# A change to a kernel

A Trainium2 kernel in Tile for eight cores. Each change is traced through the code before it is run; then its result is given, and at the end why.

## The inputs

From the reference program:

~~~python
D_MODEL = 1024
BATCH = 1
SEQ = 512
DEPTH = 2
CONV_WIDTH = 512
CONV_KSIZE = 3
ATTN_HEADS = 8
HEAD_DIM = 64
ATTN_WIDTH = ATTN_HEADS * HEAD_DIM
IDX_HEADS = 8
IDX_DIM = 64
INDEX_TOPK = 256
Q_BLOCK = 128
ROPE_THETA = 10000.0
POOL_WINDOWS = (2, 4, 8, 16)
POOL_GROUPS = 4
POOL_WIDTH = 512
POOL_GROUP_DIM = POOL_WIDTH // POOL_GROUPS
N_BRANCHES = 3
RMS_EPS = 1e-6
IN_SPLITS = (CONV_WIDTH, CONV_WIDTH, CONV_WIDTH, CONV_WIDTH,
             ATTN_WIDTH, ATTN_WIDTH, ATTN_WIDTH, ATTN_WIDTH,
             IDX_HEADS * IDX_DIM, IDX_DIM, IDX_HEADS,
             POOL_WIDTH, POOL_WIDTH,
             N_BRANCHES * D_MODEL)
IN_WIDTH = 4 * CONV_WIDTH + 4 * ATTN_WIDTH + IDX_HEADS * IDX_DIM + IDX_DIM + IDX_HEADS + 2 * POOL_WIDTH + N_BRANCHES * D_MODEL
kernel_name = "hybrid_gated_conv_dsa_pool_trunk"
_drawn_inputs = setup_float32
def setup_float32(seed: int = 0) -> dict:
    key = jax.random.key(0)
    ks = jax.random.split(key, 13)
    f32 = jnp.float32
    L = DEPTH
    return {
        "x": jax.random.normal(ks[0], (BATCH, SEQ, D_MODEL), f32),
        "norm_g": 1.0 + 0.1 * jax.random.normal(ks[1], (L, D_MODEL), f32),
        "w_in": jax.random.normal(ks[2], (L, D_MODEL, IN_WIDTH), f32) * D_MODEL ** -0.5,
        "conv_w": jax.random.normal(ks[3], (L, CONV_KSIZE, CONV_WIDTH), f32) * CONV_KSIZE ** -0.5,
        "w_out_conv": jax.random.normal(ks[4], (L, CONV_WIDTH, D_MODEL), f32) * CONV_WIDTH ** -0.5,
        "q_norm_g": 1.0 + 0.1 * jax.random.normal(ks[5], (L, HEAD_DIM), f32),
        "k_norm_g": 1.0 + 0.1 * jax.random.normal(ks[6], (L, HEAD_DIM), f32),
        "w_out_attn": jax.random.normal(ks[7], (L, ATTN_WIDTH, D_MODEL), f32) * ATTN_WIDTH ** -0.5,
        "pool_w": jax.random.normal(ks[8], (L, POOL_GROUPS, POOL_GROUP_DIM, POOL_GROUP_DIM), f32) * POOL_GROUP_DIM ** -0.5,
        "pool_scale": 1.0 + 0.1 * jax.random.normal(ks[9], (L, POOL_WIDTH), f32),
        "w_out_pool": jax.random.normal(ks[10], (L, POOL_WIDTH, D_MODEL), f32) * POOL_WIDTH ** -0.5,
        "w_o": jax.random.normal(ks[11], (L, D_MODEL, D_MODEL), f32) * D_MODEL ** -0.5,
    }
def setup_float32(seed=0):
    import zlib
    import numpy as np
    out = dict(_drawn_inputs(seed))
    spreads = {}
    factors = {'q_norm_g': 6.33, 'k_norm_g': 7.092}
    for name, (base, spread) in spreads.items():
        noise = np.random.default_rng([zlib.crc32(name.encode()), seed]).standard_normal(out[name].shape)
        drawn = base * np.exp(spread * noise) if base else spread * noise
        out[name] = __import__('jax').numpy.asarray(drawn.astype(out[name].dtype))
    for name, factor in factors.items():
        out[name] = (out[name] * factor).astype(out[name].dtype)
    return out
def setup_inputs():
    return {k: jnp.asarray(v).astype(jnp.bfloat16) for k, v in setup_float32(0).items()}
~~~

## The kernel

This version passes the check below. Parts that the changes do not touch are left out, as marked.

~~~python
from contextlib import nullcontext
import math
import numpy as np
import ml_dtypes
from concourse import mybir
import concourse.bass as bass
A = mybir.AluOpType
F = mybir.ActivationFunctionType
X = mybir.AxisListType
bf = mybir.dt.bfloat16
f16 = mybir.dt.float16
f32 = mybir.dt.float32
f8 = mybir.dt.float16
G = [list(range(8))]
NEG = -1e30
def input_shard_spec():
    return {"x": (None, ("core_a", "core_b", "hbm"), None)}
def _tables():
    inv = 1.0 / (10000.0 ** (np.arange(0, 64, 2, dtype=np.float32) / np.float32(64)))
    ang = np.arange(512, dtype=np.float32)[:, None] * inv[None, :].astype(np.float32)
    c, s = np.cos(ang).T, np.sin(ang).T
    C = np.concatenate([c, c, c, c], 0).astype(np.float32)
    S = np.concatenate([-s, s, -s, s], 0).astype(np.float32)
# ... lines 24 to 42 left out
    core = np.concatenate([C.reshape(128, 8, 64).transpose(1, 0, 2), S.reshape(128, 8, 64).transpose(1, 0, 2), mask], 2)
    return np.ascontiguousarray(core).astype(np.float32), np.eye(128).astype(ml_dtypes.bfloat16), band, rope
def kernel(tc, ins, outs):
    nc = tc.nc
    out = outs[0]
    core, ident, band, rope = _tables()
# ... lines 49 to 54 left out
    with tc.sbuf_pool(name="cst", bufs=1) as K, tc.sbuf_pool(name="wts", bufs=1) as W, \
            tc.sbuf_pool(name="act", bufs=1) as P, tc.sbuf_pool(name="tmp", bufs=1) as T, \
            tc.psum_pool(name="psc", bufs=4) as QS, tc.psum_pool(name="ppj", bufs=4) as QP:
        def ld(shape, src, dt, name, pool=K):
            t = pool.tile(shape, dt, name=name)
            nc.sync.dma_start(out=t[:], in_=src)
            return t
        def exchange(dst, src, stream, behind=None, **pat):
            slots = 20 if not opened else 1
            opened.append(stream)
            with (tc.issue_after(behind.ins) if behind is not None else nullcontext()), tc.collective(replica_groups=G, shared_outs=[dst], sems=slots, stream=f"{stream}{len(opened)}") as cc:
                r = cc.sems[-1]
                inc = cc.remote_dma_broadcast_einops(dst, src, remote_sem=r, **pat)
                trig.append(cc.triggers[-1])
                return cc.wait_inc(r, inc, acquire=[dst])
        mhalf = K.tile([128, 8], f32, name="mhalf")
        nc.vector.memset(mhalf[:], -0.5)
        warmed = T.tile([128, 1], f32, name="warmed")
        nc.scalar.activation(out=warmed[:], in_=mhalf[:, 0:1], func=F.Square)
        hh = P.tile([128, 8, 64], f16, name="hh")
        nc.vector.memset(hh[:], 0.0)
        ones = K.tile([128, 1], f32, name="ones")
        nc.vector.memset(ones[:], 1.0)
        idb = K.tile([128, 128], bf, name="idb")
        nc.scalar.dma_start(out=idb[:], in_=dident[:, :])
        x_own = ld([64, 1024], ins["x"][0], bf, "x_own")
        stg0 = K.tile([16, 128], bf, name="stg0")
        nc.scalar.dma_start(out=stg0[:], in_=ins["norm_g"][:, :].rearrange("l (k p) -> (l k) p", p=128))
        pid_act = nc.scalar.partition_id()
        tb = K.tile([128, 384], f32, name="tb")
        nc.scalar.dma_start(out=tb[:], in_=dcore[bass.ds(pid_act, 1)].rearrange("a p f -> (a p) f"))
        Co, So, cmask = tb[:, 0:64], tb[:, 64:128], tb[:, 128:384]
        idt = K.tile([128, 128], f32, name="idt")
        nc.gpsimd.tensor_copy(idt[:], idb[:])
        permt = K.tile([128, 128], f32, name="permt")
        hv2 = lambda z: z.rearrange("p (g h d) -> p g h d", g=2, h=2)
        nc.gpsimd.tensor_copy(hv2(permt[:]), hv2(idt[:])[:, :, ::-1, :])
        selt = K.tile([64, 64], f16, name="selt")
        stg = K.tile([32, 128], bf, name="stg")
        gnb = K.tile([128, 2, 2, 64], bf, name="gnb")
        chain = []
        opened = []
        trig = []
        gate = [None]
        deep = [3]
        def stream(dst, src):
            depth = deep[0]
            d = nc.sync.dma_start(out=dst, in_=src)
            if len(chain) >= depth:
                after(d, chain[-depth])
            if gate[0] is not None:
                after(d, gate[0])
                gate[0] = None
            chain.append(d)
        def after(d, e):
            tc.add_manual_dep(d.ins, e.ins.name, mybir.DependencyInfo(mybir.DependencyClass.Sync, mybir.DependencyReason.DATA), reason="pace")
# ... lines 111 to 113 left out
        def load(l, *names):
            w, wi = wl[l], w_in[l]
            def piece(t, lo, start, n, k0=0, k1=8):
                src = wi[:, k0:k1, start:start + n] if isinstance(start, int) else wi[:, k0:k1, bass.ds(start, n)]
                stream(t[:, k0:k1, lo:lo + n], src)
            for nm in names:
                if nm == "idx":
                    w["ikw"] = W.tile([128, 8, 72], bf, name=f"wikw{l}")
                    w["idx"] = W.tile([128, 8, 512], bf, name=f"widx{l}", tag="widxA" if l == 0 else "widxB")
                    w["ikr"] = W.tile([128, 8, 2, 64], bf, name=f"wikr{l}", tag="wikr")
                    piece(w["ikw"], 0, 4608, 72)
                    for k in range(0, 8, 2):
                        piece(w["idx"], 0, 4096, 512, k, k + 2)
                elif nm in ("kq", "cA", "cB", "ag"):
                    w[nm] = W.tile([128, 8, 128], bf, name=f"w{nm}{l}")
                    for i, c in enumerate({"kq": (2560, 2048), "cA": (512, 0), "cB": (1024, 1536), "ag": (3584, 5192)}[nm]):
                        piece(w[nm], 64 * i, pid * 64 + c, 64)
                elif nm == "uv":
                    w["uv"] = W.tile([128, 8, 192], bf, name=f"wuv{l}")
                    piece(w["uv"], 0, grp * 128 + 4680, 128)
                    piece(w["uv"], 128, pid * 64 + 3072, 64)
                elif nm == "mg":
                    w["mg"] = W.tile([128, 8, 384], bf, name=f"wmg{l}")
                    for b in (0, 2, 1):
                        piece(w["mg"], 128 * b, pid * 128 + (5704 + 1024 * b), 128)
                elif nm == "pw":
                    w["pw"] = W.tile([128, 64], bf, name=f"wpw{l}")
                    stream(w["pw"][:], ins["pool_w"][l, bass.ds(grp, 1), :, bass.ds(half * 64, 64)].rearrange("g c d -> (g c) d"))
                else:
                    if nm in ("wo2", "oa2"):
                        src = ins[{"wo2": "w_o", "oa2": "w_out_attn"}[nm]][l].rearrange("(k p) n -> p k n", p=128)
                        for k in {"wo2": range(4, 8), "oa2": range(2, 4)}[nm]:
                            stream(w[nm[:2]][:, k], src[:, k])
                        continue
                    key = {"oc": "w_out_conv", "op": "w_out_pool", "oa": "w_out_attn", "wo": "w_o"}[nm]
                    n = 8 if nm == "wo" else 4
                    w[nm] = W.tile([128, n, 1024], bf, name=f"w{nm}")
                    src = ins[key][l].rearrange("(k p) n -> p k n", p=128)
                    for k in range(4):
                        stream(w[nm][:, k], src[:, k])
        def rotate(l):
            eng = nc.gpsimd if l else nc.vector
            src, dst = wl[l]["ikw"][:, :, 0:64], wl[l]["ikr"]
            eng.tensor_copy(dst[:, :, 0, :], src)
            eng.tensor_copy(dst[:, :, 1, :].rearrange("p k (h d) -> p k h d", h=2), src.rearrange("p k (h d) -> p k h d", h=2)[:, :, ::-1, :])
        deep[0] = 9
        load(0, "idx")
        load(0, "kq")
        ropet = K.tile([128, 2, 4, 64], f32, name="ropet")
        bandt = K.tile([128, 272], f16, name="bandt")
        def small_tables():
            stream(ropet[:], drope[:, :, :, :])
            for i, key in enumerate(("k_norm_g", "q_norm_g")):
                nc.sync.dma_start(out=gnb[:, :, i, :], in_=ins[key][:, :].unsqueeze(0).to_broadcast([128, 2, 64]))
            nc.sync.dma_start(out=stg[18:24, 0:64], in_=ins["conv_w"][:, :, bass.ds(pid * 64, 64)].rearrange("l j c -> (l j) c"))
            nc.sync.dma_start(out=stg[24:26, 64:128], in_=ins["pool_scale"][:, bass.ds(pid * 64, 64)])
            nc.sync.dma_start(out=bandt[:], in_=dband[bass.ds(pid, 1)].rearrange("a p f -> (a p) f"))
        jt = QS.tile([128, 512], f32, name="sc")
        def keep(n, pt):
            for _ in range(n):
                nc.tensor.matmul(pt[:], hh[:, 0:2, :].rearrange("p a b -> p (a b)"), hh[:].rearrange("p a b -> p (a b)"), start=True, stop=True)
        fl = lambda z: z.rearrange("p a b -> p (a b)")
        keep(6, jt)
        gt = K.tile([128, 32], f32, name="gt")
        pg = QP.tile([128, 16], bf, name="pj")
        nc.tensor.transpose(pg[:], stg0[:], idb[0:16, 0:16])
        nc.vector.tensor_copy(gt[:, 0:16], pg[:])
        xT = K.tile([128, 8, 64], f32, name="xT0")
        px = QP.tile([128, 8, 64], bf, name="pj")
        for k in range(8):
            nc.tensor.transpose(px[:, k, :], x_own[:, k * 128:(k + 1) * 128], idb[0:64, 0:64])
        id16 = K.tile([128, 128], f16, name="id16")
        nc.gpsimd.tensor_scalar(out=id16[:], in0=idt[:], scalar1=0.5, scalar2=None, op0=A.mult)
        id2 = K.tile([128, 128], f32, name="id2")
        nc.gpsimd.tensor_scalar(out=id2[:], in0=idt[:], scalar1=2.0, scalar2=None, op0=A.mult)
        nc.gpsimd.tensor_scalar(out=selt[:], in0=idt[0:64, 0:64], scalar1=1024.0, scalar2=None, op0=A.mult)
        nc.gpsimd.memset(stg[:], 0.0)
        idh = K.tile([128, 128], f16, name="idh")
        nc.gpsimd.tensor_copy(idh[:], idt[:])
        def tables0():
            pg2 = QP.tile([128, 32], bf, name="pj")
            nc.tensor.transpose(pg2[:], stg[:], idb[0:32, 0:32])
            nc.scalar.activation(out=gt[:, 16:32], in_=pg2[:, 16:32], func=F.Copy, scale=0.5)
            for i in range(6):
                nc.gpsimd.tensor_scalar(out=cdiag[:, i, :], in0=idt[0:64, 0:64], scalar1=gt[0:64, 18 + i:19 + i], scalar2=None, op0=A.mult)
        def tables(l):
            nc.gpsimd.tensor_scalar(out=gnb[:, l, 1, :], in0=gnb[:, l, 1, :], scalar1=0.125, scalar2=None, op0=A.mult)
            for i in range(2):
                nc.gpsimd.tensor_tensor(out=rg[:, l, 0, :, i, :], in0=ropet[:, 0], in1=gnb[:, l, i, :].unsqueeze(1).to_broadcast([128, 4, 64]), op=A.mult)
                gr = gnb[:, l, i, :].rearrange("p (h d) -> p h d", h=2)[:, ::-1, :]
                nc.gpsimd.tensor_tensor(out=rg[:, l, 1, :, i, :].rearrange("p b (h d) -> p b h d", h=2), in0=ropet[:, 1].rearrange("p b (h d) -> p b h d", h=2), in1=gr.unsqueeze(1).to_broadcast([128, 4, 2, 32]), op=A.mult)
        rg = K.tile([128, 2, 2, 4, 2, 64], f32, name="rg")
        cdiag = K.tile([64, 6, 64], f16, name="cdiag")
        def layer(l, xT):
            w = wl[l]
            last = l == 1
            xg = T.tile([128, 8, 64], f32, name="xg", tag="f", bufs=6)
            xh = P.tile([128, 8, 64], f16, name="xh")
            xl = P.tile([128, 8, 64], f16, name="xl")
            hs = [slice(0, 4), slice(4, 8)]
            gl = gt[:, l * 8:l * 8 + 8]
            ssum = T.tile([64, 1], f32, name="ssum")
            if last:
                sq = T.tile([128, 8, 64], f32, name="sq", tag="f", bufs=6)
                pst = QP.tile([64, 1], f32, name="pj")
                for h in hs:
                    nc.scalar.activation(out=sq[:, h], in_=xT[:, h], func=F.Square)
                jt = QS.tile([128, 512], f32, name="sc")
                keep(2, jt)
                for k in range(8):
                    nc.tensor.matmul(pst[:], sq[:, k, :], ones[:], start=k == 0, stop=k == 7)
                    if k == 3:
                        keep(1, jt)
            else:
                pst = ssum
                sq = T.tile([64, 1024], bf, name="sq", tag="f", bufs=6)
                nc.scalar.activation(out=sq[:], in_=x_own[:], func=F.Square, accum_out=ssum[:])
            ms = T.tile([64, 1], f32, name="ms")
            rs = T.tile([64, 1], f32, name="rs")
            def rstd():
                nc.vector.tensor_scalar(out=ms[:], in0=pst[:], scalar1=1.0 / 1024, scalar2=1e-6, op0=A.mult, op1=A.add)
                nc.gpsimd.tensor_tensor(out=rs[:], in0=ms[:], in1=mhalf[0:64, 0:1], op=A.pow)
            for h in hs:
                nc.vector.tensor_tensor(out=xg[:, h], in0=(xT if last else px)[:, h], in1=gl[:, h].unsqueeze(2).to_broadcast([128, 4, 64]), op=A.mult)
            for h in hs:
                nc.scalar.copy(out=xh[:, h], in_=xg[:, h])
            if not last:
                nc.scalar.copy(out=xT[:], in_=px[:])
                rotate(0)
                rstd()
            for h in hs:
                nc.vector.tensor_tensor(out=xl[:, h], in0=xg[:, h], in1=xh[:, h], op=A.subtract)
            if last:
                rstd()
            wx = w["idx"]
            pik = QP.tile([128, 64], f32, name="pj")
# ... lines 250 to 252 left out
            k1 = T.tile([64, 64], f32, name="k1")
            nc.vector.tensor_tensor(out=k1[:], in0=pik[0:64, :], in1=Co[0:64, :], op=A.mult)
            k2 = T.tile([64, 64], f32, name="k2")
            nc.vector.tensor_tensor(out=k2[:], in0=pik[64:128, :], in1=So[64:128, :], op=A.mult)
            nc.vector.tensor_tensor(out=k1[:], in0=k1[:], in1=k2[:], op=A.add)
            pis = [QS.tile([128, 2, 64], f32, name="sc") for _ in range(2)]
            p32 = T.tile([128, 4, 64], f32, name="p32")
            piw = QP.tile([128, 8], f32, name="pj")
            prs = QP.tile([128, 64], f32, name="pj")
            nc.tensor.matmul(prs[:], rs[:].to_broadcast([64, 128]), idt[0:64, 0:64], start=True, stop=True)
            def iproj(ks, j2):
                for k in ks:
                    for j in range(2):
                        for n, hx in enumerate((xh, xl)):
                            c = (2 * j2 + j) * 128
                            nc.tensor.matmul(pis[j2][:, j, :], wx[:, k, c:c + 128], hx[:, k, :], start=k + j + n == 0, stop=k + j + n == 9)
            def iweights():
                for par in range(2):
                    for n, hx in enumerate((xh, xl)):
                        for k in range(8):
                            nc.tensor.matmul(piw[64 * par:64 * par + 64, :], hx[:, k, :], w["ikw"][:, k, 64:72], start=n + k == 0, stop=n + k == 8)
# ... lines 274 to 283 left out
            k3 = T.tile([128, 64], f32, name="k3")
            for a in range(2):
                nc.vector.tensor_tensor(out=k3[64 * a:64 * a + 64, :], in0=k1[:], in1=prs[64 * a:64 * a + 64, :], op=A.mult)
            ikx = P.tile([128, 2, 64], f16, name="ikx")
            nc.vector.tensor_copy(ikx[:, 0, :], k3[:])
            nc.vector.tensor_tensor(out=ikx[:, 1, :], in0=k3[:], in1=ikx[:, 0, :], op=A.subtract)
            IK = P.tile([128, 2, 8, 64], f16, name="IK")
            exchange(IK[:], ikx[:], "ik", repeat="R p c t -> S p c R t")
            gate[0] = nc.vector.tensor_tensor(out=hh[:], in0=xg[:], in1=prs[:].unsqueeze(1).to_broadcast([128, 8, 64]), op=A.mult)
            hT = P.tile([128, 8, 8, 64], f16, name="hT", tag="hT")
            exchange(hT[:], hh[:], "h", repeat="R p k t -> S p k R t")
            if last:
                load(1, "cA", "cB", "mg", "oc", "op", "oa")
            else:
                deep[0] = 5
                small_tables()
                load(0, "uv", "ag", "pw", "cA", "cB", "mg", "oc", "op", "oa")
                deep[0] = 3
            hTf = hT[:].rearrange("p k r t -> p k (r t)")
            if not last:
                with tc.issue_after(trig[-1].ins):
                    tables(0)
            t1 = T.tile([128, 4, 64], f32, name="t1")
            t2 = T.tile([128, 4, 64], f32, name="t2")
            iqx = P.tile([128, 2, 4, 64], f16, name="iqx")
            iwa = P.tile([128, 8], f32, name="iwa")
            def fold_t():
                pt = QP.tile([128, 8, 128], bf, name="pj")
                for k in range(8):
                    nc.tensor.transpose(pt[:, k, :], w["uv"][:, k, 0:128], idb[:])
                return pt
            def fold_c(pt):
                wuT = T.tile([128, 8, 128], bf, name="wuT", tag="f", bufs=6)
                for h in range(2):
                    nc.scalar.copy(out=wuT[:, 4 * h:4 * h + 4], in_=pt[:, 4 * h:4 * h + 4])
                return wuT
            bc = lambda z: z[:].unsqueeze(1).to_broadcast([128, 2, 64])
            js = [slice(0, 2), slice(2, 4)]
            prots = [QS.tile([128, 2, 64], f32, name="sc") for _ in range(2)]
            for hf, jj in enumerate(js):
                nc.scalar.copy(out=p32[:, jj], in_=pis[hf][:])
                nc.tensor.matmul(fl(prots[hf][:]), permt[:], fl(p32[:, jj]), start=True, stop=True)
                if last and not hf:
                    iweights()
                    put = fold_t()
            nc.scalar.copy(out=iwa[:], in_=piw[:])
            for hf, jj in enumerate(js):
                nc.vector.tensor_tensor(out=t1[:, jj], in0=p32[:, jj], in1=bc(Co), op=A.mult)
                nc.vector.tensor_tensor(out=t2[:, jj], in0=prots[hf][:], in1=bc(So), op=A.mult)
                if hf:
                    nc.vector.tensor_tensor(out=iqx[:, 1, js[0]], in0=t1[:, js[0]], in1=iqx[:, 0, js[0]], op=A.subtract)
                nc.vector.tensor_tensor(out=t1[:, jj], in0=t1[:, jj], in1=t2[:, jj], op=A.add)
                nc.scalar.copy(out=iqx[:, 0, jj], in_=t1[:, jj])
            nc.vector.tensor_tensor(out=iqx[:, 1, js[1]], in0=t1[:, js[1]], in1=iqx[:, 0, js[1]], op=A.subtract)
            accs = [cmask, None]
            for h in range(8):
                j, r0 = h // 2, 64 * (h % 2)
                ps = QS.tile([128, 256], f32, name="sc")
                for n, (a, b) in enumerate(((0, 0), (1, 0), (0, 1))):
                    for g in range(2):
                        nc.tensor.matmul(ps[64 * g:64 * g + 64, :], iqx[r0:r0 + 64, a, j, :], IK[r0:r0 + 64, b, 4 * g:4 * g + 4].rearrange("p r t -> p (r t)"), start=n == 0, stop=n == 2)
                rl = T.tile([128, 256], f32, name="rl", bufs=3)
                nc.scalar.activation(out=rl[:], in_=ps[:], func=F.Relu)
                nacc = T.tile([128, 256], f32, name=f"acc{h % 2}", bufs=2)
# ... lines 348 to 355 left out
            sco = P.tile([128, 256], f32, name="sco")
            nc.vector.tensor_tensor(out=sco[:], in0=accs[0][:], in1=accs[1][:], op=A.add)
            wk = T.tile([128, 256], f32, name="wk")
            top = T.tile([128, 128], f32, name="top")
# ... lines 360 to 365 left out
            mx = T.tile([128, 128], f32, name="mx")
            for a in range(2):
                nc.vector.scalar_tensor_tensor(out=mx[64 * a:64 * a + 64, :], in0=top[0:64, :], scalar=-1e29, in1=top[64:128, ::-1], op0=A.max, op1=A.max)
            thr = T.tile([128, 1], f32, name="thr")
            nc.vector.tensor_reduce(out=thr[:], in_=mx[:], axis=X.X, op=A.min)
            mb = P.tile([64, 2, 256], f16, name="mb")
            for a in range(2):
                mbi = nc.vector.tensor_scalar(out=mb[:, a, :], in0=sco[64 * a:64 * a + 64, :], scalar1=thr[64 * a:64 * a + 64, :], scalar2=-28672.0, op0=A.is_lt, op1=A.mult)
            def proj(nm, c0=0, ks=range(8), pt=None):
                if pt is None:
                    pt = QP.tile([128, 512], f32, name="pj")
                for k in ks:
                    nc.tensor.matmul(pt[:], w[nm][:, k, c0:c0 + 128], hTf[:, k, :], start=k == 0, stop=k == 7)
                return pt
            pk = QP.tile([128, 4, 2, 64], f32, name="pj")
            for i in range(4):
                for k in range(8):
                    nc.tensor.matmul(fl(pk[:, i]), hTf[:, k, 128 * i:128 * i + 128], w["kq"][:, k, :], start=k == 0, stop=k == 7)
            kqs = T.tile([128, 4, 2, 64], f32, name="kqs", tag="f", bufs=6)
            nc.scalar.copy(out=kqs[:], in_=pk[:])
            mss = T.tile([128, 4, 2], f32, name="mss")
            junk = T.tile([128, 64], f32, name="junk")
            wuT = fold_c(put if last else fold_t())
            wpp = W.tile([128, 8, 64], f16, name="wpp")
            vus = [P.tile([128, 4, 64], f16, name=f"vu{a}") for a in range(2)]
            def vu(a):
                pv = QP.tile([128, 4, 64], f32, name="pj")
                for i in range(4):
                    for k in range(8):
                        nc.tensor.matmul(pv[:, i, :], hTf[:, k, 128 * i:128 * i + 128], wpp[:, k, :] if a else w["uv"][:, k, 128:192], start=k == 0, stop=k == 7)
                nc.scalar.copy(out=vus[a][:], in_=pv[:])
            vu(0)
            pwp = QP.tile([128, 8, 64], f32, name="pj")
            for k in range(8):
                nc.tensor.matmul(pwp[:, k, :], wuT[:, k, :], w["pw"][:], start=True, stop=True)
            nc.scalar.copy(out=wpp[:], in_=pwp[:])
            for i in range(4):
                for b in range(2):
                    nc.scalar.activation(out=junk[:], in_=kqs[:, i, b, :], func=F.Square, accum_out=mss[:, i, b:b + 1])
            ms2 = T.tile([128, 4, 2], f32, name="ms2")
            nc.gpsimd.tensor_scalar(out=ms2[:], in0=mss[:], scalar1=1.0 / 64, scalar2=1e-6, op0=A.mult, op1=A.add)
            rss = T.tile([128, 4, 2], f32, name="rss")
            nc.gpsimd.tensor_tensor(out=fl(rss[:]), in0=fl(ms2[:]), in1=mhalf[:], op=A.pow)
            u1 = T.tile([128, 4, 2, 64], f32, name="u1", tag="f", bufs=6)
            nc.gpsimd.tensor_tensor(out=u1[:], in0=kqs[:], in1=rg[:, l, 0], op=A.mult)
            u2 = T.tile([128, 4, 2, 64], f32, name="u2", tag="f", bufs=6)
            hv = lambda z: z.rearrange("p b a (h d) -> p (b a) h d", h=2)
            nc.gpsimd.tensor_tensor(out=hv(u2[:]), in0=hv(kqs[:])[:, :, ::-1, :], in1=hv(rg[:, l, 1]), op=A.mult)
            nc.gpsimd.tensor_tensor(out=u1[:], in0=u1[:], in1=u2[:], op=A.add)
            nc.gpsimd.tensor_tensor(out=u1[:], in0=u1[:], in1=rss[:].unsqueeze(3).to_broadcast([128, 4, 2, 64]), op=A.mult)
            kqx = T.tile([128, 4, 5, 64], f16, name="kqx")
            pa = proj("ag")
            ta = T.tile([128, 512], f16, name="ta")
            nc.scalar.activation(out=ta[:], in_=pa[:], func=F.Tanh, scale=0.5)
            pas = T.tile([128, 512], f16, name="pas")
            nc.scalar.copy(out=pas[:], in_=pa[:])
            nc.scalar.activation(out=ta[:], in_=ta[:], func=F.Copy, bias=1.0)
            vu(1)
            pA = proj("cA")
            pm = QP.tile([128, 512], f32, name="pj")
            for i in range(4):
                nc.tensor.matmul(pm[64:128, 128 * i:128 * i + 128], vus[1][:, i, :], bandt[:, 0:128] if i == 0 else bandt[:, 128:256], start=True, stop=i == 0)
                if i:
                    nc.tensor.matmul(pm[64:128, 128 * i:128 * i + 16], vus[1][:, i - 1, :], bandt[:, 256:272], start=False, stop=True)
            pms = T.tile([128, 512], f16, name="pms")
            nc.scalar.copy(out=kqx[:, :, 0:4:2, :], in_=u1[:])
            nc.gpsimd.tensor_tensor(out=kqx[:, :, 4:2:-1, :], in0=u1[:], in1=kqx[:, :, 0:4:2, :], op=A.subtract)
            nc.scalar.copy(out=kqx[:, :, 1, :], in_=u1[:, :, 0, :])
            nc.scalar.activation(out=pms[64:128, :], in_=pm[64:128, :], func=F.Copy, scale=gt[64:128, 24 + l:25 + l])
            sg = T.tile([128, 512], f16, name="sg")
            nc.gpsimd.tensor_tensor(out=sg[:], in0=ta[:], in1=pas[:], op=A.mult)
            yc = P.tile([128, 512], f16, name="yc")
            yci = nc.gpsimd.tensor_tensor(out=yc[64:128, :], in0=pms[64:128, :], in1=sg[64:128, :], op=A.mult)
            YC = P.tile([64, 8, 64], f16, name="YC")
            exchange(YC[:], yc[64:128, :], "yc", behind=yci, rearrange="R p (S t) -> S p R t")
            cA = T.tile([128, 512], f32, name="cA", tag="f", bufs=6)
            nc.scalar.copy(out=cA[:], in_=pA[:])
            pB = proj("cB")
            mgs = [P.tile([128, 512], f16, name=f"mg{b}") for b in range(3)]
            def mgt(b, pt):
                nc.scalar.activation(out=mgs[b][:], in_=pt[:], func=F.Tanh, scale=0.5)
            pmg0 = proj("mg", 0)
            pkT = QP.tile([128, 2, 512], f16, name="pj")
            pkL = QP.tile([64, 512], f16, name="pj")
# ... lines 450 to 454 left out
            kqT = P.tile([128, 2, 512], f16, name="kqT")
            klT = P.tile([64, 512], f16, name="klT")
            cB = T.tile([128, 512], f32, name="cB", tag="f", bufs=6)
            nc.scalar.copy(out=cB[:], in_=pB[:])
            tg = T.tile([128, 512], f16, name="tg")
# ... lines 460 to 464 left out
            z = T.tile([128, 514], f16, name="z")
            nc.gpsimd.memset(z[:, 0:2], 0.0)
            nc.gpsimd.tensor_tensor(out=z[:, 2:514], in0=cA[:], in1=cB[:], op=A.mult)
            gb = T.tile([64, 512], f16, name="gb")
            gbi = nc.gpsimd.tensor_tensor(out=gb[:], in0=tg[64:128, :], in1=z[64:128, 2:514], op=A.mult)
            MGs = [P.tile([128, 8, 64], f16, name=f"MG{b}") for b in range(3)]
            def mgx(b, behind):
                exchange(MGs[b][:], mgs[b][:], f"mg{b}", behind=behind, rearrange="R p (S t) -> S p R t")
            MB = P.tile([64, 8, 512], f16, name="MB")
            gate[0] = mbi
            exchange(MB[:], fl(mb[:]), "mb", behind=gbi, repeat="R p f -> S p R f")
            load(l, "wo")
            pmg2 = proj("mg", 256)
            pc = QP.tile([64, 512], f32, name="pj")
            for j in range(3):
                nc.tensor.matmul(pc[:], cdiag[:, 3 * l + j, :], z[0:64, j:j + 512], start=j == 0, stop=j == 2)
            pcs = T.tile([64, 512], f16, name="pcs")
            nc.scalar.copy(out=pcs[:], in_=pc[:])
            ya = P.tile([64, 512], f16, name="ya")
            yai = nc.gpsimd.tensor_tensor(out=ya[:], in0=pcs[:], in1=gb[:], op=A.mult)
            if not last:
                with tc.issue_after(yai.ins):
                    tables(1)
            YA = P.tile([64, 8, 64], f16, name="YA")
            exchange(YA[:], ya[:], "ya", behind=yai, rearrange="R p (S t) -> S p R t")
            mgx(0, yai)
            pss = {}
            order = (3, 2, 1, 0)
            for i in order:
                n = 128 * (i + 1)
                ps = QS.tile([128, 512], f32, name="sc")
                nc.tensor.matmul(ps[:, 0:n], kqT[:, 1, 128 * i:128 * i + 128], kqT[:, 0, 0:n], start=True, stop=False)
                nc.tensor.matmul(ps[:, 0:n], kqT[0:64, 1, 128 * i:128 * i + 128], klT[:, 0:n], start=False, stop=False)
                pss[i] = ps
            pmg1 = QP.tile([128, 512], f32, name="pj")
            fill = iter(range(8))
            def mg1(n):
                for _ in range(n):
                    k = next(fill)
                    nc.tensor.matmul(pmg1[:], w["mg"][:, k, 128:256], hTf[:, k, :], start=k == 0, stop=k == 7)
            mg1(2)
            for i in order:
                n = 128 * (i + 1)
                for par in range(2):
                    nc.tensor.matmul(pss[i][64 * par:64 * par + 64, 0:n], selt[:], MB[:, 2 * i + par, 0:n], start=False, stop=True)
            mgt(2, pmg2)
            mgx(2, yai)
            yps = {}
            def gather(nm, Y):
                yps[nm] = T.tile([128, 4, 64], f16, name="yp", bufs=2)
                nc.vector.tensor_copy(yps[nm][0:64], Y[:, 0::2, :])
                nc.vector.tensor_copy(yps[nm][64:128], Y[:, 1::2, :])
            gather("op", YC)
            nms, pes, rsums, ptl, pTs = {}, {}, {}, {}, {}
            def amax(i):
                n = 128 * (i + 1)
                nms[i] = T.tile([128, 1], f32, name="nm", bufs=4)
                nc.vector.tensor_reduce(out=nms[i][:], in_=pss[i][:, 0:n], axis=X.X, op=A.max, negate=True)
                pes[i] = T.tile([128, n], f16, name=f"pe{i}")
                rsums[i] = T.tile([128, 1], f32, name="rsum", bufs=4)
                nc.scalar.activation(out=pes[i][:], in_=pss[i][:, 0:n], func=F.Exp, bias=nms[i][:], scale=1.0, accum_out=rsums[i][:])
            def adiag(i):
                ri = T.tile([128, 1], f32, name="ri", bufs=4)
                nc.vector.reciprocal(ri[:], rsums[i][:])
                dg = T.tile([128, 128], f16, name="dg", bufs=4)
                nc.vector.tensor_scalar(out=dg[:], in0=id16[:], scalar1=ri[:], scalar2=None, op0=A.mult)
                pt = QP.tile([128, 4, 128], f32, name="pj") if i > 1 else QS.tile([128, 4, 128], f32, name="sc")
                ptl[i] = pt[:, 0:i + 1]
                for k in range(i + 1):
                    nc.tensor.matmul(ptl[i][:, k, :], pes[i][:, 128 * k:128 * k + 128], dg[:], start=True, stop=True)
            yo = P.tile([64, 512], f16, name="yo")
            def apv(i):
                c = slice(128 * i, 128 * i + 128)
                pv = QS.tile([64, 128], f32, name="sc")
                for k in range(i + 1):
                    nc.tensor.matmul(pv[:], vus[0][:, k, :], pTs[i][:, k, :], start=k == 0, stop=k == i)
                return nc.vector.tensor_tensor(out=yo[:, c], in0=pv[:], in1=sg[0:64, c], op=A.mult)
            def oproj(wt, y):
                po = QP.tile([128, 8, 64], f32, name="pj")
                for d in range(8):
                    for k in range(4):
                        nc.tensor.matmul(po[:, d, :], wt[:, k, 128 * d:128 * d + 128], y[:, k, :], start=k == 0, stop=k == 3)
                return po
            def gated(b, po):
                mm = T.tile([128, 512], f16, name=f"mm{b}", tag="f", bufs=6)
                nc.vector.scalar_tensor_tensor(out=mm[:], in0=fl(MGs[b][:]), scalar=1.0, in1=fl(po[:]), op0=A.add, op1=A.mult)
                return mm
            def tcopy(i, copy=nc.scalar.copy):
                pTs[i] = T.tile([128, i + 1, 128], f16, name=f"pT{i}")
                copy(out=pTs[i][:], in_=ptl[i])
            for i in order:
                amax(i)
            mg1(4)
            adiag(3)
            mg1(1)
            adiag(2)
            mg1(1)
            tcopy(3)
            adiag(1)
# ... lines 564 to 567 left out
            mgt(1, pmg1)
            for i in order:
                gate[0] = apv(i)
            YB = P.tile([64, 8, 64], f16, name="YB")
            exchange(YB[:], yo[:], "yb", rearrange="R p (S t) -> S p R t")
            mgx(1, trig[-1])
            load(l, "wo2")
            if not last:
                load(1, "idx", "kq", "uv", "ag", "pw")
                with tc.issue_after(trig[-1].ins):
                    rotate(1)
            gather("oc", YA)
            yb = T.tile([128, 4, 64], f16, name="yb")
            mm2 = gated(2, oproj(w["op"], yps["op"]))
            nc.vector.tensor_copy(yb[0:64], YB[:, 0::2, :])
            nc.vector.tensor_copy(yb[64:128], YB[:, 1::2, :])
            mm0 = gated(0, oproj(w["oc"], yps["oc"]))
            mer = T.tile([128, 512], f16, name="mac", tag="f", bufs=6)
            nc.vector.tensor_tensor(out=mer[:], in0=mm0[:], in1=mm2[:], op=A.add)
            mrg = T.tile([128, 8, 64], f16, name="mrg", tag="pooled")
            mm = T.tile([128, 512], f16, name="mm1", tag="f", bufs=6)
            for hf in range(2):
                c = slice(256 * hf, 256 * hf + 256)
                po = QP.tile([128, 4, 64], f32, name="pj")
                for d in range(4):
                    for k in range(4):
                        nc.tensor.matmul(po[:, d, :], w["oa"][:, k, 512 * hf + 128 * d:512 * hf + 128 * d + 128], yb[:, k, :], start=k == 0, stop=k == 3)
                nc.vector.scalar_tensor_tensor(out=mm[:, c], in0=fl(MGs[1][:])[:, c], scalar=1.0, in1=fl(po[:]), op0=A.add, op1=A.mult)
                nc.vector.tensor_tensor(out=fl(mrg[:])[:, c], in0=mm[:, c], in1=mer[:, c], op=A.add)
            if not last:
                xn = K.tile([128, 8, 64], f32, name="xT1")
                pws = [QP.tile([128, 4, 64], f32, name="pj") for _ in range(2)]
# ... lines 600 to 603 left out
                                nc.tensor.matmul(pws[dh][:, d, :], w["wo"][:, k, 512 * dh + 128 * d:512 * dh + 128 * d + 128], mrg[:, k, :], start=k + d == 0, stop=k + d == 10)
# ... lines 605 to 609 left out
            for g in range(2):
                pw = QP.tile([128, 256], f32, name="pj")
# ... lines 612 to 615 left out
            xo = P.tile([128, 2, 256], bf, name="xo")
            OXt = W.tile([128, 8, 512], bf, name="OX", tag="widxA")
            OX = OXt[:].rearrange("p a b -> p (a b)").rearrange("p (g r c) -> p g r c", g=2, r=8)
# ... lines 619 to 622 left out
                        nc.tensor.matmul(pws[g][64 * hf:64 * hf + 64, :], mrg[:, k, :], w["wo"][:, k, c:c + 256], start=False, stop=k == 7)
# ... lines 624 to 630 left out
        ET = mybir.EngineType
# ... lines 632 to 635 left out
~~~

## The check

Each version is built for the chip and then run in the instruction-level simulator with its race detector on. The run must end, and the outputs must be finite and agree with the reference within bounds. A version can fail by a data race, a semaphore race, a deadlock, NaN or inf, wrong values, a read of memory that it has not written, or a refusal by the build. The simulator fills memory that was never written with NaN and refuses most reads of bytes that still belong to an earlier tile. Tile gives a tile its slot at its first write; tiles of one tag take their slots in the order in which the code first writes them, while other ready work may be reordered; a deadlock over slots is found when the kernel is built.

## Change 1, to the kernel above

~~~diff
--- before.py
+++ after.py
@@ -89,7 +89,7 @@
         permt = K.tile([128, 128], f32, name="permt")
         hv2 = lambda z: z.rearrange("p (g h d) -> p g h d", g=2, h=2)
         nc.gpsimd.tensor_copy(hv2(permt[:]), hv2(idt[:])[:, :, ::-1, :])
-        selt = K.tile([64, 64], f16, name="selt")
+        selt = K.tile([128, 64], f16, name="selt")
         stg = K.tile([32, 128], bf, name="stg")
         gnb = K.tile([128, 2, 2, 64], bf, name="gnb")
         chain = []
@@ -140,19 +140,18 @@
                     w["pw"] = W.tile([128, 64], bf, name=f"wpw{l}")
                     stream(w["pw"][:], ins["pool_w"][l, bass.ds(grp, 1), :, bass.ds(half * 64, 64)].rearrange("g c d -> (g c) d"))
                 else:
-                    if nm in ("wo2", "oa2"):
-                        src = ins[{"wo2": "w_o", "oa2": "w_out_attn"}[nm]][l].rearrange("(k p) n -> p k n", p=128)
-                        for k in {"wo2": range(4, 8), "oa2": range(2, 4)}[nm]:
-                            stream(w[nm[:2]][:, k], src[:, k])
-                        continue
-                    key = {"oc": "w_out_conv", "op": "w_out_pool", "oa": "w_out_attn", "wo": "w_o"}[nm]
-                    n = 8 if nm == "wo" else 4
-                    w[nm] = W.tile([128, n, 1024], bf, name=f"w{nm}")
-                    src = ins[key][l].rearrange("(k p) n -> p k n", p=128)
-                    for k in range(4):
-                        stream(w[nm][:, k], src[:, k])
+                    key = {"oc": "w_out_conv", "op": "w_out_pool", "oa": "w_out_attn"}.get(nm, "w_o")
+                    lo, hi = {"wo": (0, 6), "wo2": (6, 8)}.get(nm, (0, 4))
+                    if key == "w_o":
+                        src = ins[key][l].rearrange("(k p) n -> p k n", p=128)
+                    else:
+                        src = ins[key][l].rearrange("(p k) n -> p k n", k=4)
+                    if lo == 0:
+                        w[nm] = W.tile([128, 8 if nm == "wo" else 4, 1024], bf, name=f"w{nm}")
+                    for k in range(lo, hi):
+                        stream(w[nm[:2]][:, k], src[:, k])
         def rotate(l):
-            eng = nc.gpsimd if l else nc.vector
+            eng = nc.gpsimd
             src, dst = wl[l]["ikw"][:, :, 0:64], wl[l]["ikr"]
             eng.tensor_copy(dst[:, :, 0, :], src)
             eng.tensor_copy(dst[:, :, 1, :].rearrange("p k (h d) -> p k h d", h=2), src.rearrange("p k (h d) -> p k h d", h=2)[:, :, ::-1, :])
@@ -182,11 +181,13 @@
         px = QP.tile([128, 8, 64], bf, name="pj")
         for k in range(8):
             nc.tensor.transpose(px[:, k, :], x_own[:, k * 128:(k + 1) * 128], idb[0:64, 0:64])
+        rotate(0)
         id16 = K.tile([128, 128], f16, name="id16")
         nc.gpsimd.tensor_scalar(out=id16[:], in0=idt[:], scalar1=0.5, scalar2=None, op0=A.mult)
         id2 = K.tile([128, 128], f32, name="id2")
         nc.gpsimd.tensor_scalar(out=id2[:], in0=idt[:], scalar1=2.0, scalar2=None, op0=A.mult)
-        nc.gpsimd.tensor_scalar(out=selt[:], in0=idt[0:64, 0:64], scalar1=1024.0, scalar2=None, op0=A.mult)
+        for a in range(2):
+            nc.gpsimd.tensor_scalar(out=selt[64 * a:64 * a + 64, :], in0=idt[64 * a:64 * a + 64, 64 * a:64 * a + 64], scalar1=1024.0, scalar2=None, op0=A.mult)
         nc.gpsimd.memset(stg[:], 0.0)
         idh = K.tile([128, 128], f16, name="idh")
         nc.gpsimd.tensor_copy(idh[:], idt[:])
@@ -212,18 +213,18 @@
             xl = P.tile([128, 8, 64], f16, name="xl")
             hs = [slice(0, 4), slice(4, 8)]
             gl = gt[:, l * 8:l * 8 + 8]
+            jt2 = QS.tile([128, 512], f32, name="sc")
             ssum = T.tile([64, 1], f32, name="ssum")
             if last:
                 sq = T.tile([128, 8, 64], f32, name="sq", tag="f", bufs=6)
                 pst = QP.tile([64, 1], f32, name="pj")
                 for h in hs:
                     nc.scalar.activation(out=sq[:, h], in_=xT[:, h], func=F.Square)
-                jt = QS.tile([128, 512], f32, name="sc")
-                keep(2, jt)
+                keep(2, jt2)
                 for k in range(8):
                     nc.tensor.matmul(pst[:], sq[:, k, :], ones[:], start=k == 0, stop=k == 7)
                     if k == 3:
-                        keep(1, jt)
+                        keep(1, jt2)
             else:
                 pst = ssum
                 sq = T.tile([64, 1024], bf, name="sq", tag="f", bufs=6)
@@ -239,12 +240,12 @@
                 nc.scalar.copy(out=xh[:, h], in_=xg[:, h])
             if not last:
                 nc.scalar.copy(out=xT[:], in_=px[:])
-                rotate(0)
                 rstd()
             for h in hs:
                 nc.vector.tensor_tensor(out=xl[:, h], in0=xg[:, h], in1=xh[:, h], op=A.subtract)
             if last:
                 rstd()
+            keep(1 if last else 2, jt2)
             wx = w["idx"]
             pik = QP.tile([128, 64], f32, name="pj")
             for n, hx in enumerate((xh, xl)):
@@ -259,6 +260,7 @@
             p32 = T.tile([128, 4, 64], f32, name="p32")
             piw = QP.tile([128, 8], f32, name="pj")
             prs = QP.tile([128, 64], f32, name="pj")
+            keep(1, jt2)
             nc.tensor.matmul(prs[:], rs[:].to_broadcast([64, 128]), idt[0:64, 0:64], start=True, stop=True)
             def iproj(ks, j2):
                 for k in ks:
@@ -293,7 +295,7 @@
             hT = P.tile([128, 8, 8, 64], f16, name="hT", tag="hT")
             exchange(hT[:], hh[:], "h", repeat="R p k t -> S p k R t")
             if last:
-                load(1, "cA", "cB", "mg", "oc", "op", "oa")
+                load(1, "uv", "ag", "pw", "cA", "cB", "mg", "oc", "op", "oa")
             else:
                 deep[0] = 5
                 small_tables()
@@ -325,16 +327,18 @@
                 nc.tensor.matmul(fl(prots[hf][:]), permt[:], fl(p32[:, jj]), start=True, stop=True)
                 if last and not hf:
                     iweights()
-                    put = fold_t()
             nc.scalar.copy(out=iwa[:], in_=piw[:])
+            V = lambda o, a, b, op: nc.vector.tensor_tensor(out=o, in0=a, in1=b, op=op)
+            for jj in js:
+                V(t1[:, jj], p32[:, jj], bc(Co), A.mult)
             for hf, jj in enumerate(js):
-                nc.vector.tensor_tensor(out=t1[:, jj], in0=p32[:, jj], in1=bc(Co), op=A.mult)
-                nc.vector.tensor_tensor(out=t2[:, jj], in0=prots[hf][:], in1=bc(So), op=A.mult)
-                if hf:
-                    nc.vector.tensor_tensor(out=iqx[:, 1, js[0]], in0=t1[:, js[0]], in1=iqx[:, 0, js[0]], op=A.subtract)
-                nc.vector.tensor_tensor(out=t1[:, jj], in0=t1[:, jj], in1=t2[:, jj], op=A.add)
-                nc.scalar.copy(out=iqx[:, 0, jj], in_=t1[:, jj])
-            nc.vector.tensor_tensor(out=iqx[:, 1, js[1]], in0=t1[:, js[1]], in1=iqx[:, 0, js[1]], op=A.subtract)
+                V(t2[:, jj], prots[hf][:], bc(So), A.mult)
+            for jj in js:
+                V(iqx[:, 0, jj], t1[:, jj], t2[:, jj], A.add)
+            for jj in js:
+                V(t1[:, jj], t1[:, jj], iqx[:, 0, jj], A.subtract)
+            for jj in js:
+                V(iqx[:, 1, jj], t1[:, jj], t2[:, jj], A.add)
             accs = [cmask, None]
             for h in range(8):
                 j, r0 = h // 2, 64 * (h % 2)
@@ -368,9 +372,8 @@
                 nc.vector.scalar_tensor_tensor(out=mx[64 * a:64 * a + 64, :], in0=top[0:64, :], scalar=-1e29, in1=top[64:128, ::-1], op0=A.max, op1=A.max)
             thr = T.tile([128, 1], f32, name="thr")
             nc.vector.tensor_reduce(out=thr[:], in_=mx[:], axis=X.X, op=A.min)
-            mb = P.tile([64, 2, 256], f16, name="mb")
-            for a in range(2):
-                mbi = nc.vector.tensor_scalar(out=mb[:, a, :], in0=sco[64 * a:64 * a + 64, :], scalar1=thr[64 * a:64 * a + 64, :], scalar2=-28672.0, op0=A.is_lt, op1=A.mult)
+            mb = P.tile([128, 256], f16, name="mb")
+            mbi = nc.vector.tensor_scalar(out=mb[:], in0=sco[:], scalar1=thr[:], scalar2=-28672.0, op0=A.is_lt, op1=A.mult)
             def proj(nm, c0=0, ks=range(8), pt=None):
                 if pt is None:
                     pt = QP.tile([128, 512], f32, name="pj")
@@ -385,7 +388,7 @@
             nc.scalar.copy(out=kqs[:], in_=pk[:])
             mss = T.tile([128, 4, 2], f32, name="mss")
             junk = T.tile([128, 64], f32, name="junk")
-            wuT = fold_c(put if last else fold_t())
+            wuT = fold_c(fold_t())
             wpp = W.tile([128, 8, 64], f16, name="wpp")
             vus = [P.tile([128, 4, 64], f16, name=f"vu{a}") for a in range(2)]
             def vu(a):
@@ -395,10 +398,11 @@
                         nc.tensor.matmul(pv[:, i, :], hTf[:, k, 128 * i:128 * i + 128], wpp[:, k, :] if a else w["uv"][:, k, 128:192], start=k == 0, stop=k == 7)
                 nc.scalar.copy(out=vus[a][:], in_=pv[:])
             vu(0)
+            pa = proj("ag")
             pwp = QP.tile([128, 8, 64], f32, name="pj")
             for k in range(8):
                 nc.tensor.matmul(pwp[:, k, :], wuT[:, k, :], w["pw"][:], start=True, stop=True)
-            nc.scalar.copy(out=wpp[:], in_=pwp[:])
+            pA = proj("cA")
             for i in range(4):
                 for b in range(2):
                     nc.scalar.activation(out=junk[:], in_=kqs[:, i, b, :], func=F.Square, accum_out=mss[:, i, b:b + 1])
@@ -414,14 +418,13 @@
             nc.gpsimd.tensor_tensor(out=u1[:], in0=u1[:], in1=u2[:], op=A.add)
             nc.gpsimd.tensor_tensor(out=u1[:], in0=u1[:], in1=rss[:].unsqueeze(3).to_broadcast([128, 4, 2, 64]), op=A.mult)
             kqx = T.tile([128, 4, 5, 64], f16, name="kqx")
-            pa = proj("ag")
+            nc.scalar.copy(out=wpp[:], in_=pwp[:])
             ta = T.tile([128, 512], f16, name="ta")
             nc.scalar.activation(out=ta[:], in_=pa[:], func=F.Tanh, scale=0.5)
             pas = T.tile([128, 512], f16, name="pas")
             nc.scalar.copy(out=pas[:], in_=pa[:])
             nc.scalar.activation(out=ta[:], in_=ta[:], func=F.Copy, bias=1.0)
             vu(1)
-            pA = proj("cA")
             pm = QP.tile([128, 512], f32, name="pj")
             for i in range(4):
                 nc.tensor.matmul(pm[64:128, 128 * i:128 * i + 128], vus[1][:, i, :], bandt[:, 0:128] if i == 0 else bandt[:, 128:256], start=True, stop=i == 0)
@@ -436,8 +439,8 @@
             nc.gpsimd.tensor_tensor(out=sg[:], in0=ta[:], in1=pas[:], op=A.mult)
             yc = P.tile([128, 512], f16, name="yc")
             yci = nc.gpsimd.tensor_tensor(out=yc[64:128, :], in0=pms[64:128, :], in1=sg[64:128, :], op=A.mult)
-            YC = P.tile([64, 8, 64], f16, name="YC")
-            exchange(YC[:], yc[64:128, :], "yc", behind=yci, rearrange="R p (S t) -> S p R t")
+            YC = P.tile([128, 4, 64], f16, name="YC")
+            exchange(YC[:], yc[64:128, :], "yc", behind=yci, rearrange="R (b k) (S t) -> S (R b) k t", sizes={"b": 16})
             cA = T.tile([128, 512], f32, name="cA", tag="f", bufs=6)
             nc.scalar.copy(out=cA[:], in_=pA[:])
             pB = proj("cB")
@@ -470,9 +473,9 @@
             MGs = [P.tile([128, 8, 64], f16, name=f"MG{b}") for b in range(3)]
             def mgx(b, behind):
                 exchange(MGs[b][:], mgs[b][:], f"mg{b}", behind=behind, rearrange="R p (S t) -> S p R t")
-            MB = P.tile([64, 8, 512], f16, name="MB")
+            MB = P.tile([128, 8, 256], f16, name="MB")
             gate[0] = mbi
-            exchange(MB[:], fl(mb[:]), "mb", behind=gbi, repeat="R p f -> S p R f")
+            exchange(MB[:], mb[:], "mb", behind=gbi, repeat="R p f -> S p R f")
             load(l, "wo")
             pmg2 = proj("mg", 256)
             pc = QP.tile([64, 512], f32, name="pj")
@@ -485,36 +488,32 @@
             if not last:
                 with tc.issue_after(yai.ins):
                     tables(1)
-            YA = P.tile([64, 8, 64], f16, name="YA")
-            exchange(YA[:], ya[:], "ya", behind=yai, rearrange="R p (S t) -> S p R t")
+            YA = P.tile([128, 4, 64], f16, name="YA")
+            exchange(YA[:], ya[:], "ya", behind=yai, rearrange="R (b k) (S t) -> S (R b) k t", sizes={"b": 16})
             mgx(0, yai)
             pss = {}
             order = (3, 2, 1, 0)
             for i in order:
                 n = 128 * (i + 1)
-                ps = QS.tile([128, 512], f32, name="sc")
-                nc.tensor.matmul(ps[:, 0:n], kqT[:, 1, 128 * i:128 * i + 128], kqT[:, 0, 0:n], start=True, stop=False)
-                nc.tensor.matmul(ps[:, 0:n], kqT[0:64, 1, 128 * i:128 * i + 128], klT[:, 0:n], start=False, stop=False)
-                pss[i] = ps
+                pss[i] = QS.tile([128, 512], f32, name="sc")
+                nc.tensor.matmul(pss[i][:, 0:n], kqT[:, 1, 128 * i:128 * i + 128], kqT[:, 0, 0:n], start=True, stop=False)
+            for i in order:
+                n = 128 * (i + 1)
+                nc.tensor.matmul(pss[i][:, 0:n], kqT[0:64, 1, 128 * i:128 * i + 128], klT[:, 0:n], start=False, stop=False)
             pmg1 = QP.tile([128, 512], f32, name="pj")
             fill = iter(range(8))
             def mg1(n):
                 for _ in range(n):
                     k = next(fill)
                     nc.tensor.matmul(pmg1[:], w["mg"][:, k, 128:256], hTf[:, k, :], start=k == 0, stop=k == 7)
-            mg1(2)
             for i in order:
                 n = 128 * (i + 1)
                 for par in range(2):
-                    nc.tensor.matmul(pss[i][64 * par:64 * par + 64, 0:n], selt[:], MB[:, 2 * i + par, 0:n], start=False, stop=True)
+                    for a in range((n + 255) // 256):
+                        c1 = min(256, n - 256 * a)
+                        nc.tensor.matmul(pss[i][64 * par:64 * par + 64, 256 * a:256 * a + c1], selt[64 * a:64 * a + 64, :], MB[64 * a:64 * a + 64, 2 * i + par, 0:c1], start=False, stop=256 * (a + 1) >= n)
             mgt(2, pmg2)
             mgx(2, yai)
-            yps = {}
-            def gather(nm, Y):
-                yps[nm] = T.tile([128, 4, 64], f16, name="yp", bufs=2)
-                nc.vector.tensor_copy(yps[nm][0:64], Y[:, 0::2, :])
-                nc.vector.tensor_copy(yps[nm][64:128], Y[:, 1::2, :])
-            gather("op", YC)
             nms, pes, rsums, ptl, pTs = {}, {}, {}, {}, {}
             def amax(i):
                 n = 128 * (i + 1)
@@ -554,7 +553,7 @@
                 copy(out=pTs[i][:], in_=ptl[i])
             for i in order:
                 amax(i)
-            mg1(4)
+            mg1(6)
             adiag(3)
             mg1(1)
             adiag(2)
@@ -568,20 +567,16 @@
             mgt(1, pmg1)
             for i in order:
                 gate[0] = apv(i)
-            YB = P.tile([64, 8, 64], f16, name="YB")
-            exchange(YB[:], yo[:], "yb", rearrange="R p (S t) -> S p R t")
+            YB = P.tile([128, 4, 64], f16, name="YB")
+            exchange(YB[:], yo[:], "yb", rearrange="R (b k) (S t) -> S (R b) k t", sizes={"b": 16})
             mgx(1, trig[-1])
             load(l, "wo2")
             if not last:
-                load(1, "idx", "kq", "uv", "ag", "pw")
+                load(1, "idx", "kq")
                 with tc.issue_after(trig[-1].ins):
                     rotate(1)
-            gather("oc", YA)
-            yb = T.tile([128, 4, 64], f16, name="yb")
-            mm2 = gated(2, oproj(w["op"], yps["op"]))
-            nc.vector.tensor_copy(yb[0:64], YB[:, 0::2, :])
-            nc.vector.tensor_copy(yb[64:128], YB[:, 1::2, :])
-            mm0 = gated(0, oproj(w["oc"], yps["oc"]))
+            mm2 = gated(2, oproj(w["op"], YC))
+            mm0 = gated(0, oproj(w["oc"], YA))
             mer = T.tile([128, 512], f16, name="mac", tag="f", bufs=6)
             nc.vector.tensor_tensor(out=mer[:], in0=mm0[:], in1=mm2[:], op=A.add)
             mrg = T.tile([128, 8, 64], f16, name="mrg", tag="pooled")
@@ -591,7 +586,7 @@
                 po = QP.tile([128, 4, 64], f32, name="pj")
                 for d in range(4):
                     for k in range(4):
-                        nc.tensor.matmul(po[:, d, :], w["oa"][:, k, 512 * hf + 128 * d:512 * hf + 128 * d + 128], yb[:, k, :], start=k == 0, stop=k == 3)
+                        nc.tensor.matmul(po[:, d, :], w["oa"][:, k, 512 * hf + 128 * d:512 * hf + 128 * d + 128], YB[:, k, :], start=k == 0, stop=k == 3)
                 nc.vector.scalar_tensor_tensor(out=mm[:, c], in0=fl(MGs[1][:])[:, c], scalar=1.0, in1=fl(po[:]), op0=A.add, op1=A.mult)
                 nc.vector.tensor_tensor(out=fl(mrg[:])[:, c], in0=mm[:, c], in1=mer[:, c], op=A.add)
             if not last:
~~~

### Trace

1. The diff, in order:
   - `selt` grows from [64, 64] to [128, 64].
   - `load` streams `wo` as pieces 0–5 and `wo2` as 6–7. `oc`, `op` and `oa` use the row order `(p k)`. `oa2` goes.
   - `rotate(0)` moves from VectorE to GpSimd and earlier.
   - `selt` is filled by two GpSimd instructions.
   - `jt2`, a QS tile of tag `sc`, replaces the layer-1 `jt`, with more `keep` calls.
   - The layer-1 loads of `uv`, `ag`, `pw` move into layer 1, and `fold_t` moves later.
   - The `iqx` arithmetic is reordered.
   - `mb` becomes [128, 256] and `MB` [128, 8, 256].
   - `pa`, `pA` and the `wpp` copy are reordered among the QP tiles.
   - `YC`, `YA`, `YB` become [128, 4, 64], and the gathers go.
   - The score matmuls split in two loops, and the mask matmuls run per key half `a`.

2. `selt` and `idt`. For a=1 the source is `idt[64:128, 64:128]`, a diagonal of ones, and the output is `selt[64:128, :]`. Input and output share their partitions, and `idt` was written earlier by a GpSimd copy over all 128. So each half of `selt` is 1024 times the identity.

3. Weight order. Does `(p k)` agree with `YC`? The pattern `R (b k) (S t) -> S (R b) k t` with b=16 has k=4. Channel 4b+k of core R lands in partition 16R+b, index k. The weight row at (p, k) is 4p+k = 64R+4b+k. Checks: R=0,b=0,k=0 gives row 0; R=3,b=5,k=2 gives partition 53 and row 214; R=7,b=15,k=3 gives partition 127 and row 511. These agree for all three branches.
   `w[nm[:2]]` resolves `wo2` to `w["wo"]`, whose eight pieces are covered by 0–5 and 6–7.
   On the source side (b k) is one uniform run of 64 partitions in the same element order as the destination's b, k, t. How the exchange helper lowers `sizes` is not printed, and nothing is concluded from that.

4. `rotate(0)`. `ikw` is streamed by `load(0, "idx")` earlier in the code, and `ikr` is created there too. The copies wait for that DMA alone, which waits on no GpSimd instruction. The `stg` memset now follows the copies, and the DMAs into `stg` come later, in `small_tables()`. No cycle appears.

5. `jt2`. In layer 0 the order of first writes under `sc` is `jt`, `jt2`, `pis[0]`, `pis[1]`, which are four slots of four. `prots` then needs released slots, and the uses of `jt` and `jt2` end before `prs`. Nothing reads `jt2`. `hh` is zeroed before layer 0 and holds layer-0 values in layer 1, so `keep` reads written bytes. The later write of `hh` is ordered by Tile behind those reads.

6. `iqx`. `iqx[:, 0]` is t1+t2 in fp16. `t1` then becomes t1−hi, and `iqx[:, 1]` is (t1−hi)+t2, which is the residual. `t1` is overwritten only after its read in the sum. The intermediate is fp32. The values hold.

7. QP slots, four. First writes run `pk`, `pt`, `pv`, `pa`, `pwp`, `pA`, `pv`, `pm`. `pwp` takes the slot of `pk`, freed by the `kqs` copy. `pA` takes that of `pt`, freed by `fold_c`. The second `pv` takes the first's, freed by the `vus[0]` copy. `pm` takes that of `pwp`, freed by the `wpp` copy. ScalarE reaches each without needing the tile that waits. In layer 1 `uv`, `ag` and `pw` are loaded before `fold_t` uses them, into the names `wuv1`, `wag1` and `wpw1`. No deadlock is seen.

8. Mask contents. `sco` holds key half a in partitions 64a to 64a+63, so `mb[64a+q, c]` is query q and key 256a+c. `MB` carries that per core R. For i=0, n=128: a=0 only, 128 columns. For i=1, n=256: a=0, 256 columns. For i=2, n=384: a=0 with 256 columns, a=1 with 128. For i=3, n=512: a=0 and a=1 with 256 each. The columns `256 * a:256 * a + c1` match the keys, and the product is 1024 × −28672. `stop` is set on the last a only, and the Trainium skill (PSUM) states that `last_mm` has no observable effect. The arithmetic is right.

9. Where those matmuls sit in the array. For i=3, par=0:
   - a=0: `selt[0:64, :]`, `MB[0:64, 6, 0:256]` into `pss[3][0:64, 0:256]`.
   - a=1: `selt[64:128, :]`, `MB[64:128, 6, 0:256]` into `pss[3][0:64, 256:512]`.

   Each contracts 64 partitions with 64 output partitions. The first starts at row 0 and the second at row 64, so they are two row tiles, (0, 0) and (64, 0). `pss[3]` is [128, 512] fp32, 2 KiB per partition, exactly one bank. Both write partitions 0–63 of that bank, quadrants 0 and 1.

10. Does anything order the two writes? Tile gives two TensorE instructions queue order only. The Trainium skill (PSUM) states that different row tiles may not access the same bank at the same time, that software must keep them apart, and that two TensorE writes from different row tiles of one tiling mode into one bank × quadrant raise the collision error. Disjoint columns do not help, because the bank is the unit. The skill's TensorE page states that packed matmuls on different row tiles run concurrently, starting about 4 ns apart. Completion in program order does not keep their streams apart.
    The two are adjacent in the loop, with no instruction or semaphore between them. Once `MB` has arrived, both are ready.

11. Does the old text have that pair? It used `selt[:]` and `MB[:, 2 * i + par, 0:n]`, always rows 0–63, so only column tiles differed. The indexer score matmuls alternate `r0` between 0 and 64, but each h has its own `ps`. So the pair is new. It recurs for par=1 (partitions 64–127) and for i=2; i=1 and i=0 have a=0 only.

12. The remaining places. Splitting the score matmuls into two loops keeps `start=True` once per bank, before the accumulating ones. The `mg1` counts are 6, 1, 1, eight in all. `YC`, `YA` and `YB` are read as [128, 64] operands after their exchange's wait.

13. Weighing. Weight order, mask values, slots and residuals close. The unseen part is how the exchange lowers `sizes`. The fault that follows from the printed lines is the back-to-back mask matmuls for i=3 and i=2, two row tiles writing one bank and the same quadrants with nothing ordering them. It is present in every schedule that keeps them adjacent and is met in layer 0. The forecast is a PSUM bank conflict between two TensorE writes.

Verdict before the run: it fails with a data race (chance of passing: 23 in 100).

### Result

The version failed with a data race.

~~~text
concourse.bass_interp.WorkerRaceCondition: Worker process crashed during simulation: 1 (exit code 1), 3 (exit code 1), 4 (exit code 1), 5 (exit code 1), 6 (exit code 1), 7 (exit code 1), 8 (exit code 1)
Worker 1 raised bass_rust.PsumBankConflict: PSUM bank conflict (core 0): PE WRITE(sc_852) and the earlier PE WRITE(sc_852) both use PSUM bank 2, partitions 0-31, and nothing orders them: the earlier instruction is PE instruction #727 and engine PE is only synchronized with PE instructions through #687. PSUM collision: two Tensor Engine matmuls from different row tiles (stationary operands at SBUF partitions 0 and 64, tiling mode 64x64) write the same PSUM bank quadrant (partitions 0-63 and 0-63) without ordering. The PE array runs different row tiles of one tiling mode concurrently; on trn2 th [cut]
Prior Instruction I-865 :  PE Matmult wait:S[DMAHOSTGEN3_88]>=64 out=[dt.float32@sc_852_set:[[512, 64], [1, 256]]] in=[dt.float16@MB_806_set+1536:[[2048, 64], [1, 256]], dt.float16@selt_136_set:[[64, 64], [1, 64]]] start_tensor_calc=False stop_tensor_calc=False tile_size=(64, 64) tile_position=(0, 0) ldweights=False  layer=timed_kernel
Current Instruction I-866 :  PE Matmult out=[dt.float32@sc_852_set+256:[[512, 64], [1, 256]]] in=[dt.float16@MB_806_set+132608:[[2048, 64], [1, 256]], dt.float16@selt_136_set+4096:[[64, 64], [1, 64]]] start_tensor_calc=False stop_tensor_calc=True tile_size=(64, 64) tile_position=(64, 0) ldweights=False  layer=timed_kernel
Prior Instruction Traceback:
File "kernel.py", line 628, in kernel
x1 = layer(0, xT)
File "kernel.py", line 514, in layer
nc.tensor.matmul(pss[i][64 * par:64 * par + 64, 256 * a:256 * a + c1], selt[64 * a:64 * a + 64, :], MB[64 * a:64 * a + 64, 2 * i + par, 0:c1], start=False, stop=256 * (a + 1) >= n)
~~~

## Trying a fix

Steps 9 and 10 found it. The earlier write, I-865, is the `a=0` mask matmul at `tile_position=(0, 0)`; I-866 is `a=1` at (64, 0), sharing bank 2 of `sc_852`. Contracting all 128 partitions, with zeros for the other key half, leaves one row tile.

~~~diff
--- before.py
+++ after.py
@@ -90,5 +90,5 @@
         hv2 = lambda z: z.rearrange("p (g h d) -> p g h d", g=2, h=2)
         nc.gpsimd.tensor_copy(hv2(permt[:]), hv2(idt[:])[:, :, ::-1, :])
-        selt = K.tile([128, 64], f16, name="selt")
+        selt = K.tile([128, 128], f16, name="selt")
         stg = K.tile([32, 128], bf, name="stg")
         gnb = K.tile([128, 2, 2, 64], bf, name="gnb")
@@ -187,6 +187,5 @@
         id2 = K.tile([128, 128], f32, name="id2")
         nc.gpsimd.tensor_scalar(out=id2[:], in0=idt[:], scalar1=2.0, scalar2=None, op0=A.mult)
-        for a in range(2):
-            nc.gpsimd.tensor_scalar(out=selt[64 * a:64 * a + 64, :], in0=idt[64 * a:64 * a + 64, 64 * a:64 * a + 64], scalar1=1024.0, scalar2=None, op0=A.mult)
+        nc.gpsimd.tensor_scalar(out=selt[:], in0=idt[:], scalar1=1024.0, scalar2=None, op0=A.mult)
         nc.gpsimd.memset(stg[:], 0.0)
         idh = K.tile([128, 128], f16, name="idh")
@@ -512,5 +511,5 @@
                     for a in range((n + 255) // 256):
                         c1 = min(256, n - 256 * a)
-                        nc.tensor.matmul(pss[i][64 * par:64 * par + 64, 256 * a:256 * a + c1], selt[64 * a:64 * a + 64, :], MB[64 * a:64 * a + 64, 2 * i + par, 0:c1], start=False, stop=256 * (a + 1) >= n)
+                        nc.tensor.matmul(pss[i][64 * par:64 * par + 64, 256 * a:256 * a + c1], selt[:, 64 * a:64 * a + 64], MB[:, 2 * i + par, 0:c1], start=False, stop=256 * (a + 1) >= n)
             mgt(2, pmg2)
             mgx(2, yai)
~~~

Columns `64 * a:64 * a + 64` of the scaled identity are zero outside key half `a`, and `MB` is finite and fully written, so the sums stay exact. Both matmuls now span every row; only column tiles differ, as for `pm` and `piw`. `selt` gains 128 bytes per partition, while `MB` had halved. The open risks are the `sizes` exchanges and later layer-1 hazards that the first stop hid; passing is likelier than not. Chance of passing: 82 in 100.

The patched version passed the check.

The patched version passed, so no two row tiles are left unordered in one bank, and the exchanges with `sizes` and layer 1 hold in the simulator; it was not run on a chip. The patch cures the fault without adding a wait. It gives up contracting only 64 partitions: half the rows of each mask matmul now multiply by zero. The one loop serves `i = 3` and `i = 2`, and no other printed place needs mending. Of the two tiles that the try names for comparison, only `piw` is written through two column tiles; every `pm` matmul writes partitions 64 to 127.

## Why change 1 failed

The Trainium skill's PSUM page gives the deciding rule: different row tiles must not access one bank at the same time, and software must keep them apart. Queue order does not do that. Before the change each mask matmul took all its keys from one set of rows, so only column tiles differed, and those may share a bank on disjoint partitions.

A run on the chip would go wrong too: that page measured error 1004 at four or more fp32 columns per matmul for such a pair, and these write 256 each, or 128 for the last half of `i = 2`.

The trace in hindsight. Steps 9 and 10 decided it, and they hold: the message confirms the two row tiles, the shared bank and the missing order. Step 11 rightly finds the pair new. Step 3 left open the unprinted lowering of `sizes`; the patched version keeps those patterns and its outputs agree with the reference, so they hold.

To carry over. When matmuls take their operands from different partition ranges, so that they run as different row tiles of one tiling mode, check whether their outputs share a PSUM bank and quadrant; disjoint columns and TensorE queue order do not separate two row tiles.
